# A change to a kernel

A Trainium2 kernel in raw Bass. Each change is traced through the code before it is run; then its result is given, and at the end why.

## The inputs

From the reference program:

~~~python
D_MODEL = 1024
BATCH = 1
SEQ = 256
DEPTH = 2
GRID_W = 64
CTX_LEN = 256
CONV_CH = 256
CONV_WIDTH = 31
NAT_HEADS = 4
NAT_HEAD_DIM = 64
NAT_W = NAT_HEADS * NAT_HEAD_DIM
NAT_KH = 8
NAT_KW = 16
FNET_GROUPS = 4
FNET_GROUP_DIM = 64
FNET_W = FNET_GROUPS * FNET_GROUP_DIM
GQA_Q_HEADS = 8
GQA_KV_HEADS = 2
GQA_HEAD_DIM = 64
GQA_Q_W = GQA_Q_HEADS * GQA_HEAD_DIM
GQA_KV_W = GQA_KV_HEADS * GQA_HEAD_DIM
GQA_WINDOW = 128
GQA_BLOCK = 128
ROPE_BASE = 10000.0
PEER_HEADS = 8
PEER_N_KEYS = 128
PEER_N_EXPERTS = PEER_N_KEYS * PEER_N_KEYS
PEER_TOPK = 16
PEER_D_KEY = 256
PEER_CHUNK = 128
N_BRANCH = 4
LN_EPS = 1e-5
NEG_INF = -1e30
DEEPNORM_ALPHA = (2 * DEPTH) ** 0.25
DEEPNORM_BETA = (8 * DEPTH) ** -0.25
IN_SIZES = (2 * CONV_CH, NAT_W, NAT_W, NAT_W, FNET_W, GQA_Q_W, GQA_KV_W, GQA_KV_W, N_BRANCH * D_MODEL)
IN_TOTAL = sum(IN_SIZES)
kernel_name = "hybrid_parallel_branch_peer_diffusion_block"
_drawn_inputs = setup_inputs
def setup_inputs(seed: int = 0) -> dict:
    key = jax.random.key(seed)
    ks = jax.random.split(key, 28)
    f32 = jnp.float32
    D = D_MODEL
    L = DEPTH
    def nrm(k, shape, s):
        return jax.random.normal(k, shape, f32) * s
    return {
        "x": nrm(ks[0], (BATCH, SEQ, D), 1.0),
        "c": nrm(ks[1], (BATCH, D), 1.0),
        "ctx": nrm(ks[2], (BATCH, CTX_LEN, D), 1.0),
        "c_ctx": nrm(ks[3], (D,), 1.0),
        "w_ada": nrm(ks[4], (L, D, 6 * D), D ** -0.5),
        "b_ada": nrm(ks[5], (L, 6 * D), 0.01),
        "w_in": nrm(ks[6], (L, D, IN_TOTAL), D ** -0.5),
        "b_in": nrm(ks[7], (L, IN_TOTAL), 0.01),
        "conv_w": nrm(ks[8], (L, CONV_WIDTH, CONV_CH), CONV_WIDTH ** -0.5),
        "conv_b": nrm(ks[9], (L, CONV_CH), 0.01),
        "conv_ln_g": 1.0 + nrm(ks[10], (L, CONV_CH), 0.1),
        "conv_ln_b": nrm(ks[11], (L, CONV_CH), 0.01),
        "nat_rpb": nrm(ks[12], (L, NAT_HEADS, 2 * NAT_KH - 1, 2 * NAT_KW - 1), 0.1),
        "gqa_sink": nrm(ks[13], (L, GQA_Q_HEADS), 1.0),
        "w_branch_a": nrm(ks[14], (L, CONV_CH, D), CONV_CH ** -0.5),
        "w_branch_b": nrm(ks[15], (L, NAT_W, D), NAT_W ** -0.5),
        "w_branch_c": nrm(ks[16], (L, FNET_W, D), FNET_W ** -0.5),
        "w_branch_d": nrm(ks[17], (L, GQA_Q_W, D), GQA_Q_W ** -0.5),
        "w_out": nrm(ks[18], (L, D, D), D ** -0.5 * DEEPNORM_BETA),
        "ln1_g": 1.0 + nrm(ks[19], (L, D), 0.1),
        "ln1_b": nrm(ks[20], (L, D), 0.01),
        "peer_wq": nrm(ks[21], (L, D, PEER_HEADS * PEER_D_KEY), D ** -0.5),
        "peer_k1": nrm(ks[22], (L, PEER_HEADS, PEER_N_KEYS, PEER_D_KEY // 2), (PEER_D_KEY // 2) ** -0.5),
        "peer_k2": nrm(ks[23], (L, PEER_HEADS, PEER_N_KEYS, PEER_D_KEY // 2), (PEER_D_KEY // 2) ** -0.5),
        "peer_u": nrm(ks[24], (L, PEER_N_EXPERTS, D), D ** -0.5),
        "peer_v": nrm(ks[25], (L, PEER_N_EXPERTS, D), DEEPNORM_BETA),
        "ln2_g": 1.0 + nrm(ks[26], (L, D), 0.1),
        "ln2_b": nrm(ks[27], (L, D), 0.01),
    }
def setup_inputs(seed=0):
    import zlib
    import numpy as np
    out = dict(_drawn_inputs(seed))
    spreads = {}
    factors = {'b_in': 4.754,
     'conv_b': 16.24,
     'conv_ln_b': 22.208,
     'nat_rpb': 5.342,
     'gqa_sink': 8.0,
     'ln2_b': 2.857}
    for name, (base, spread) in spreads.items():
        noise = np.random.default_rng([zlib.crc32(name.encode()), seed]).standard_normal(out[name].shape)
        drawn = base * np.exp(spread * noise) if base else spread * noise
        out[name] = __import__('jax').numpy.asarray(drawn.astype(out[name].dtype))
    for name, factor in factors.items():
        out[name] = (out[name] * factor).astype(out[name].dtype)
    return out
~~~

## The kernel

This version passes the check below. Parts that the changes do not touch are left out, as marked.

~~~python
import concourse.bass as bass
from concourse import mybir
from contextlib import ExitStack
F32 = mybir.dt.float32
BF16 = mybir.dt.bfloat16
U32 = mybir.dt.uint32
ALU = mybir.AluOpType
ACT = mybir.ActivationFunctionType
AX = mybir.AxisListType.X
D = 1024
P = 128
TOK = 256
# ... lines 13 to 18 left out
DH = 64
NAT_H, GQA_H = 4, 8
# ... lines 21 to 23 left out
KEPT = 3
# ... lines 25 to 31 left out
LOWEST = -3.0e38
C_NV, C_GQ, C_GK, C_GV, C_GATE = 8, 12, 16, 17, 18
R_ADA, R_CB, R_CG, R_CLB, R_GQ, R_CW, R_L1, R_L2, R_END = 50, 98, 100, 102, 104, 108, 170, 186, 202
GRP = 4
# ... lines 36 to 41 left out
TILE = 2 * D
# ... lines 43 to 49 left out
LAT0, CTX0, LAT1 = 0, 1, 2
class Front:
    def __init__(self, layer, stream, units, own, tiles=tuple(range(TT)), weights=None):
        self.l, self.s, self.units, self.own, self.tiles, self.weights = layer, stream, units, own, tiles, weights
        self.t0, self.nt = tiles[0], len(tiles)
# ... lines 55 to 57 left out
        self.l, self.s, self.f, self.front, self.early, self.apart = layer, stream, f, front, early, apart
UNITS_CV = [("T", 0, 0, ("cv", 0)), ("T", 0, 1, ("cv", 1)), ("T", 1, 0, ("cv", 2)), ("T", 1, 1, ("cv", 3))]
UNITS_Q = [("T", 2, 0, ("nq", 0)), ("T", 2, 1, ("nq", 1))]
UNITS_K = [("T", 3, 0, ("nk", 0)), ("T", 3, 1, ("nk", 1))]
UNITS_V = [("N", 4, 0, 0), ("N", 4, 0, 1)]
UNITS_F = [("N", 5, 1, 0), ("N", 5, 1, 1)]
UNITS_GQ = [("Q", 6, 0, ("gq", 0)), ("Q", 6, 1, ("gq", 1)), ("Q", 7, 0, ("gq", 2)), ("Q", 7, 1, ("gq", 3))]
UNITS_GKV = [("T", 8, 0, ("gk", 0)), ("V", 8, 1, 0), ("V", 8, 1, 1)]
ALL_UNITS = UNITS_CV + UNITS_Q + UNITS_K + UNITS_V + UNITS_F + UNITS_GQ + UNITS_GKV
# ... lines 67 to 69 left out
FL0 = Front(0, 0, ALL_UNITS, True)
FC0 = Front(0, 1, REST_UNITS, True)
FL1 = Front(1, 0, ALL_UNITS, True)
KV1A = Front(1, 1, UNITS_K + UNITS_V[0:1] + UNITS_GKV[0:2], False, (0,))
# ... lines 74 to 76 left out
BL1 = Back(1, 0, LAT1, FL1, True, True)
# ... lines 78 to 80 left out
ORDER = [LAT0, CTX0, LAT1]
SLACK = 2 * GRP
SCRIPT = [("ada", 0, 0, 4), ("norm", KV0), ("ada", 0, 4, 8), ("norm", FL0), ("front", KV0), ("front", FL0),
          ("back", BL0),
# ... lines 85 to 97 stand in the diff
    def __init__(self):
        self.seen, self.ready, self.done, self.limit = [], 0, 0, TT * P
    def token(self, experts):
        next(experts)
        self.done += 1
    def run(self, parts, experts, tile_ready=None):
        credit = 0.0
        for what, *args in SCRIPT:
            if what == "after":
                turn, tile, slack = args
                while self.done < turn * TOK + (tile + 1) * P + slack:
                    assert self.done < min(self.ready, self.limit)
                    self.token(experts)
                continue
            for step in parts[what](*args):
                self.seen.append(step)
                if step == TILE_READY:
                    self.ready += P
                    if tile_ready:
                        tile_ready()
                    continue
                room = min(self.ready, self.limit)
                credit = credit + SHARE[step] if self.done < room else 0.0
                while credit >= 1.0 and self.done < room:
                    self.token(experts)
                    credit -= 1.0
            if what == "residual":
                self.limit += P
class Chain:
    def __init__(self, eng, sem):
        self.eng, self.sem, self.n = eng, sem, 0
    def add(self, ins):
        self.n += 1
        ins.then_inc(self.sem, 1)
        return ins
    def wait(self):
        self.eng.wait_ge(self.sem, self.n)
    def link(self, ins):
        self.add(ins)
        self.wait()
# ... lines 138 to 154 stand in the diff
    n = dict(xnT=r.nt, u_ready=r.nt, unit=len(r.units), unit_act=act, unit_dve=len(r.units) - act)
    if r.own:
        n["unit"] += 6
        n["unit_act"] += 6
        n["h_gated"] = int(r in VECTOR_TAPS)
        if r.s == 0:
            n.update(ropemm=1, roped=1)
    return n
def build(nc, x, ctx, ccols, cols_c, w_ada, w_rows, w_in, w_gate, w_out, w_q, w_key, b_in, nat_bias, gqa_sink, peer_uv0, peer_uv1,
          ident_c, wave_c, band_c, iota_c, strip_c, out):
    es = ExitStack()
    with es:
        def sb(name, shape, dt=F32):
            return es.enter_context(nc.sbuf_tensor(name, shape, dt))
        def sem(name):
            return es.enter_context(nc.semaphore(name))
        def part(of, at, shape, dt=F32):
            n = 1
            for d_ in shape:
                n *= d_
            v = of[:, at:at + n]
            if dt != F32:
                v = v.bitcast(dt)
            if len(shape) == 2:
                v = v.rearrange("p (a b) -> p a b", a=shape[0])
            elif len(shape) == 3:
                v = v.rearrange("p (a b c) -> p a b c", a=shape[0], b=shape[1])
            return v
        ring = sb("ring", [P, SLOTS, 2 * D])
        mix = sb("mix", [P, 4 * TILE])
        uT = sb("uT", [P, KD, TOK])
        scratch = sb("scratch", [P, TT, D])
        W = sb("W", [P, NW, SLOT])
        X = sb("X", [P, 2, TT, D])
# ... lines 189 to 193 left out
        nkb_c = sb("nkb_c", [P, 2, TOK])
        gkc = sb("gkc", [P, TOK])
        nvf_c = sb("nvf_c", [P, TT, 4 * P])
        gvb_c = sb("gvb_c", [P, TT, P])
        brow = sb("brow", [P, 5 * P])
        sink = sb("sink", [P, GQA_H])
        ident = sb("ident", [P, P])
        band = sb("band", [P, TT, TOK])
# ... lines 202 to 210 left out
        stage_c = sb("stage_c", [P, 2, 2 * P])
# ... lines 212 to 217 left out
        st = sb("st", [P, 3, 12])
        qcols = sb("qcols", [P, DEPTH, 6])
        zero = sb("zero", [P, 1])
        bst = sb("bst", [P, TT, 2, 6])
        mv = sb("mv", [P, TT, 2])
        sd = sb("sd", [P, TT])
# ... lines 224 to 229 stand in the diff
        cv = part(mix, 14 * TOK, [4, TOK])
        hsq = part(mix, 14 * TOK, [2, TOK])
        hstd = part(mix, 16 * TOK, [TOK])
        nq = part(mix, 18 * TOK, [2, TOK])
        gqk = part(mix, 20 * TOK, [5, TOK])
        nkb_l = part(mix, 25 * TOK, [2, TOK])
        nvf_l = part(mix, 27 * TOK, [TT, 4 * P])
        gvb_l = part(mix, 31 * TOK, [TT, P])
        scr = scratch[:, :, :].rearrange("p t d -> p (t d)")
        t5 = part(scr, 0, [5, TOK])
        PT = part(mix, 14 * TOK, [4 * TOK])
# ... lines 241 to 272 left out
        bias = part(small, 0, [TT, NAT_H, TOK])
# ... lines 274 to 282 left out
        nkb, nvf, gvb = [nkb_l, nkb_c], [nvf_l, nvf_c], [gvb_l, gvb_c]
        PS = es.enter_context(nc.psum_tensor("PS", [P, 8 * 512], F32))
        kept_gates = nc.dram_tensor("kept_gates", [KD, P, KEPT * TOK], F32, kind="Internal").ap()
        xrows = nc.dram_tensor("xrows", [3, TT, 2, GRP, NR, 3, D // 2], BF16, kind="Internal").ap()
        def bank(i, a=0, b=512):
            return PS[:, i * 512 + a:i * 512 + b]
# ... lines 289 to 310 left out
        query_land = [sem(f"query_weights_landed{k}") for k in range(SLOTS)]
        mod_s = sem("mod_ready")
# ... lines 313 to 319 stand in the diff
                self.base = base
            def __getitem__(self, n):
                return stage[n]
            def at(self, n, v):
                return v + self.base.get(n, 0)
        at_of = {}
        reached = {}
        for what, *args in SCRIPT:
            if what == "after" or what == "ada":
                continue
            key = args[0]
            if what == "residual":
                at_of[what, key, args[1]] = At(dict(reached))
            if what != "residual" or not args[1]:
                at_of[what, key] = At(dict(reached))
            if what == "front":
                adds = front_counts(key)
# ... lines 337 to 343 stand in the diff
        dotted = sem("half_rows_dotted")
        summed = sem("halves_summed")
# ... lines 346 to 354 left out
        woven = {}
# ... lines 356 to 363 left out
        def y_of(f, tt):
            return ysb[:, :] if tt == 0 else scratch[:, 1, :] if f == CTX0 else y_second
        def s_of(s, n, e):
            return bank((6 if s == 0 and n % 2 else 2) + e)
        def exp_of(s, n):
# ... lines 369 to 374 stand in the diff
            return bank(m % (4 if m < KD else 2), 0, P)
        def query_pass(b):
            return 16 * ([c for c in OF.values() if c.apart].index(b) + 1)
        @block.sync
        def _(sp):
# ... lines 380 to 443 left out
            def back(b):
# ... lines 445 to 451 left out
                        merge_slot[j] = wtile(a["merged"], a.at("merged", 2 * j + 2), kept_gates[j],
                                              w_gate[l, j, :, TILE + 2 * P:GATE_A],
                                              w_gate[l, j, :, GATE_A + TILE + 2 * P:GATE_A + GATE_B])
                    else:
                        wtile(a["gate"], a.at("gate", 4 * j + 2), w_gate[l, j, :, 0:GATE_A])
                        if b is BL0:
                            rtile()
                        wtile(a["gate"], a.at("gate", 4 * j + 4), w_gate[l, j, :, GATE_A:GATE_A + GATE_B])
# ... lines 460 to 472 left out
                for t in range(8):
                    wtile(a["wo"], a.at("wo", KD + 2 * t + 2), w_q[l, t])
                    if t == 2:
                        sp.wait_ge(a["xnT"], a.at("xnT", TT))
                        sp.dma_start(scr, w_key[l]).then_inc(a["kT_land"], 16)
            def early(b):
                a, before = at_of["early", b], at_of["back", BC0]
                sp.wait_ge(before["sel_s"], before.at("sel_s", 2 * TT))
                sp.dma_start(bias[:, :, :, :], nat_bias[1]).then_inc(bias_s, 16)
# ... lines 482 to 487 stand in the diff
                    sp.wait_ge(a["x_new"], a.at("x_new", tt + 1))
# ... lines 489 to 495 stand in the diff
            sp.wait_ge(out_s, 16 * TT)
        @block.gpsimd
        def _(pool):
# ... lines 499 to 505 left out
            G.memset(zero[:, :], 0.0).then_inc(set_up, 1)
            pool.wait_ge(set_up, 7)
            def ada(l, lo, hi):
                for i in range(lo, hi):
                    yield "ada"
            def norm(r):
                for tt in r.tiles:
                    yield "ln"
            def front(r):
# ... lines 515 to 541 left out
            def back(b):
# ... lines 543 to 570 left out
                    for half in range(2):
                        yield "wq"
# ... lines 573 to 578 stand in the diff
            weave = woven["pool"] = Weave()
            asked = [0]
# ... lines 581 to 598 left out
            def ask_ahead():
# ... lines 600 to 602 left out
            def experts():
# ... lines 604 to 610 stand in the diff
            tiles, landed = [0], [0] * NW
            def arrived(transfers=1):
# ... lines 613 to 631 left out
            def ada(l, lo, hi):
# ... lines 633 to 665 left out
                    yield from transposes(a, at_of["norm", r], r.tiles)
# ... lines 667 to 694 left out
                        for _ in transposes(at_of["front", FL0], at_of["norm", FL0], FL0.tiles, (6, 0)):
# ... lines 696 to 867 left out
                def scores(tt, c):
                    n = 4 * tt + c
                    pe.wait_ge(a["wo_s"], a.at("wo_s", base + 16 * tt + 4 * c + 4))
                    if n == 0:
                        pe.wait_ge(a["x_mid"], a.at("x_mid", TT))
                    if n >= 2:
                        pe.wait_ge(a["sc_s"], a.at("sc_s", n - 1))
                    for j in range(4):
                        last = T.matmul(bank(4 + c % 2, j * P, (j + 1) * P), qT[:, c % 2, j, tt * P:(tt + 1) * P],
                                        keys[:, 4 * c + j, :], start=True, stop=True)
                    last.then_inc(a["sc_ps"], 1)
# ... lines 879 to 915 left out
            def back(b):
                a, l, s = at_of["back", b], b.l, b.s
                nk = 4 if s == 0 else 2
                def scores(n):
                    br, c, qt = JOBS[n]
                    before = 2 if s == 0 else 1
                    if n >= before:
                        pe.wait_ge(a["sm"], a.at("sm", n - before + 1))
                    rows_ = [slice(e * DH, (e + 1) * DH) for e in range(2)]
                    of_q = (nq, gqk)[br]
                    if br == 0:
                        ks = [nkb[st_][:, c, :] for st_ in ((0, 1) if s == 0 else (1,))]
                    else:
                        ks = [gqk[:, 4, :], gkc[:, :]] if s == 0 else [gkc[:, :]]
                    for m, k_ in enumerate(ks):
                        for e in range(2):
                            last = T.matmul(s_of(s, n, e)[:, m * TOK:(m + 1) * TOK], of_q[rows_[e], c, qt * P:(qt + 1) * P],
                                            k_[rows_[e], :], start=True, stop=True)
                    last.then_inc(a["S"], 1)
                def transposed(n):
                    pe.wait_ge(a["pn"], a.at("pn", n + 1))
                    if n >= 1:
                        pe.wait_ge(a["pts"], a.at("pts", n))
                    for e in range(2):
                        for q in range(nk):
                            to = bank((4, 0)[e], q * P, (q + 1) * P) if s == 0 else bank(4, (2 * e + q) * P, (2 * e + q + 1) * P)
                            last = T.matmul(to, exp_of(s, n)[:, e, q * P:(q + 1) * P], stage_c[:, n % 2, e * P:(e + 1) * P],
                                            start=True, stop=True)
                    last.then_inc(a["ptp"], 1)
                def values(n):
                    br, c, qt = JOBS[n]
                    pe.wait_ge(a["pts"], a.at("pts", n + 1))
                    if n >= 1:
                        pe.wait_ge(a["y"], a.at("y", n))
                    for q in range(nk):
                        st_ = (0, 0, 1, 1)[q] if s == 0 else 1
                        for e in range(2):
                            if br == 0:
                                v_ = nvf[st_][:, q % 2, (2 * c + e) * DH:(2 * c + e + 1) * DH]
                            else:
                                v_ = gvb[st_][:, q % 2, e * DH:(e + 1) * DH]
                            last = T.matmul(PS[e * DH:(e + 1) * DH, 5 * 512:5 * 512 + P], v_,
# ... lines 958 to 965 stand in the diff
                        transposed(n - 2)
                    ahead = n - len(JOBS) - s
                    if not b.early and 0 <= ahead < 2:
# ... lines 969 to 971 left out
                    if n >= 3:
                        values(n - 3)
                    if s == 1 and n + 1 < len(JOBS):
# ... lines 975 to 981 stand in the diff
                        yield from conv(a)
                    pe.wait_ge(a["ya"], a.at("ya", 1))
                    yield from gates(a, begun[0])
# ... lines 985 to 1054 left out
                for q in range(8):
                    if q == 7:
                        pe.wait_ge(a["sel"], a.at("sel", 1))
                        T.transpose(bank(4, 0, P), isel[:, 0, :], ident[:, :])
                        T.transpose(bank(4, P, 2 * P), ts[:, :, :].rearrange("p h k -> p (h k)"), ident[:, :])\
                            .then_inc(a["selT"], 1)
# ... lines 1061 to 1066 stand in the diff
                r0, r1, r2 = row_banks(f, tt)
                row(r0, mod[:, l, s, 40:48]).then_inc(a["rows2"], 1)
# ... lines 1069 to 1079 left out
            def experts():
# ... lines 1081 to 1120 left out
            for s_ in range(2):
                for k in range(KD):
                    last = T.matmul(bank(6 * s_ + k // 4, (k % 4) * P, (k % 4 + 1) * P),
# ... lines 1124 to 1130 stand in the diff
            act.wait_ge(first, 16 * 4)
            act.wait_ge(set_up, 7)
            A(silu_c[:, :, 0:2], cc[:, :, :], ACT.Silu).then_inc(silu_s, 1)
            for s_ in range(2):
                act.wait_ge(crow_p, s_ + 1)
                A(crow[:, s_, :], two(6 * s_), ACT.Copy).then_inc(crow_s, 1)
            def ada_copy(l, i, pb):
# ... lines 1138 to 1140 left out
                A(stage_c[:, i % 2, :], bank(pb, 0, 2 * P), ACT.Copy).then_inc(ada_c, 1)
            def ada(l, lo, hi):
# ... lines 1143 to 1145 left out
            def norm(r):
# ... lines 1147 to 1284 left out
                def scores(tt, c):
                    act.wait_ge(a["sc_ps"], a.at("sc_ps", 4 * tt + c + 1))
                    if not tt and c >= 2:
                        act.wait_ge(a["top"], a.at("top", c - 1))
                    to = segs_b[:, 4 * c:4 * c + 4, :].rearrange("p g n -> p (g n)") if tt else segs_a[:, c % 2, :]
                    A(to, bank(4 + c % 2), ACT.Copy).then_inc(a["sc_s"], 1)
# ... lines 1291 to 1354 left out
            def back(b):
                a, l, s = at_of["back", b], b.l, b.s
                w = 2 * TOK if s == 0 else TOK
                def exps(n):
                    br, c, qt = JOBS[n]
                    q, ex = n % 3, exp_of(s, n)
                    act.wait_ge(a["sm"], a.at("sm", n + 1))
                    for e in range(2):
                        last = A(ex[:, e, :], ex[:, e, :], ACT.Exp, bias=st[:, q, 4 + e:5 + e],
                                 accum_out=st[:, q, 6 + e:7 + e])
                    if br:
                        last = A(st[:, q, 8:10], st[:, q, 8:10], ACT.Exp)
                    last.then_inc(a["exp"], 1)
                def probs(n):
                    act.wait_ge(a["ptp"], a.at("ptp", n + 1))
                    if n >= 1:
                        act.wait_ge(a["O"], a.at("O", n))
                    if s == 0:
                        A(PT[:, 0:w], bank(4), ACT.Copy)
                        A(PT[:, w:2 * w], bank(0), ACT.Copy).then_inc(a["pts"], 1)
                    else:
                        A(PT[:, 0:2 * w], bank(4), ACT.Copy).then_inc(a["pts"], 1)
                def outputs(n):
                    br, c, qt = JOBS[n]
                    act.wait_ge(a["O"], a.at("O", n + 1))
# ... lines 1380 to 1386 stand in the diff
                        probs(n - 2)
                    if n >= 3:
                        outputs(n - 3)
# ... lines 1390 to 1413 left out
                for u in range(21):
                    yield "wq"
                    if u < 16:
                        act.wait_ge(a["wo"], a.at("wo", KD + u + 1))
                        A(qT[:, u // 4 % 2, u % 4, :], bank(2 + u % 2, 0, TOK), ACT.Copy).then_inc(a["wo_s"], 1)
# ... lines 1419 to 1422 left out
                    if u >= 4 and (u % 4 == 1 and u < 16 or u == 16):
# ... lines 1424 to 1426 left out
                        for tt in range(TT):
                            act.wait_ge(a["sc_ps"], a.at("sc_ps", 2 * c + tt + 1))
                            A(segs[:, c % 2, tt, :], bank(4 + tt), ACT.Copy).then_inc(a["sc_s"], 1)
                    yield "wq"
                for q in range(8):
                    if q == 7:
# ... lines 1433 to 1438 stand in the diff
                    if q == 1:
                        spread(at_of["residual", f, tt], 0, 1)
                    yield "res"
            def experts():
                for q, f in enumerate(ORDER):
# ... lines 1444 to 1451 left out
                    for n in range(TOK):
# ... lines 1453 to 1458 left out
                        if k == GRP - 1:
                            act.wait_ge(summed, q * NG + g + 1)
                            A(ge[:, g % 2, :], hdot[:, g % 2, :], ACT.Gelu).then_inc(gelu_s, 1)
                            if g + 2 < NG:
                                x_rows(g + 2)
                            if g % NR == NR - 1:
# ... lines 1465 to 1469 left out
                                if f == CTX0 and tt:
                                    for parity in range(2):
                                        act.wait_ge(kept_s[parity], 8 * KD)
# ... lines 1473 to 1479 stand in the diff
            ch = Chain(dve, dch_s)
            def stats(srcs, inc, t0=0):
                for t, src in enumerate(srcs):
                    for q in range(2):
                        ch.add(V.bn_stats(bst[:, t0 + t, q, :], src[:, q * 512:(q + 1) * 512]))
                ch.wait()
# ... lines 1486 to 1538 left out
            def convolve(r):
# ... lines 1540 to 1544 left out
                V.tensor_tensor(hpad[:, :, half:half + TOK], cv[:, 0:2, :], cv[:, 2:4, :], ALU.mult).then_inc(a["h_gated"], 1)
                dve.wait_ge(a["h_gated"], a.at("h_gated", 1))
                for t in range(TAPS):
                    for c in range(2):
                        tap = cols[:, r.l, R_CW + 2 * t + c:R_CW + 2 * t + c + 1]
                        if t:
                            dve.wait_ge(dch_s, ch.n - 1)
                            ins = V.scalar_tensor_tensor(hacc[:, c, :], hpad[:, c, t:t + TOK], tap, hacc[:, c, :], ALU.mult, ALU.add)
# ... lines 1553 to 1571 left out
                yield from normed_rows(at_of["norm", r], r.s, 0, r.tiles)
# ... lines 1573 to 1720 left out
            def merge(a):
                for j in range(KD):
                    kept = W[:, merge_slot[j], 0:KEPT * TOK].rearrange("p (g t) -> p g t", g=KEPT)
                    for m in range(2):
# ... lines 1725 to 1730 left out
                        ins = V.tensor_tensor(mT[:, j, :], mT[:, j, :], prod[:, m, :] if m else kept[:, 0, :], ALU.add)
# ... lines 1732 to 1736 left out
            def back(b):
# ... lines 1738 to 1742 left out
                def bounded(n):
# ... lines 1744 to 1750 left out
                    for e in range(2):
                        if s == 0:
                            m_ = bias[:, qt, 2 * c + e, :] if br == 0 else band[:, qt, :]
                            ch.add(V.tensor_tensor_reduce(out=ex[:, e, 0:TOK], in0=s_of(s, n, e)[:, 0:TOK], in1=m_,
                                                          accum_out=st[:, q, e:e + 1], **go))
                        ch.add(V.tensor_tensor_reduce(out=ex[:, e, w - TOK:w], in0=s_of(s, n, e)[:, w - TOK:w], in1=none,
                                                      accum_out=st[:, q, 2 + e:3 + e], **go))
# ... lines 1758 to 1764 left out
                        V.tensor_tensor(st[:, q, 8:10], of_c, st[:, q, 4:6], ALU.add).then_inc(a["sm"], 1)
                    else:
                        V.tensor_scalar(st[:, q, 4:6], st[:, q, 2:4], -1.0, None, ALU.mult).then_inc(a["sm"], 1)
                def normed(n):
                    br, c, qt = JOBS[n]
                    q, d = n % 3, n % 2
                    dve.wait_ge(a["exp"], a.at("exp", n + 1))
                    if n >= 2:
                        dve.wait_ge(a["ptp"], a.at("ptp", n - 1))
                    if br:
                        ch.link(V.tensor_tensor(st[:, q, 6:8], st[:, q, 6:8], st[:, q, 8:10], ALU.add))
                    ch.link(V.reciprocal(st[:, q, 10:12], st[:, q, 6:8]))
                    for e in range(2):
                        last = V.tensor_scalar(stage_c[:, d, e * P:(e + 1) * P], ident[:, :], st[:, q, 10 + e:11 + e], None,
                                               ALU.mult)
                        if e:
# ... lines 1781 to 1787 stand in the diff
                        normed(n - 1)
                    if b is BL0:
# ... lines 1790 to 1934 left out
            def apart(b, a):
# ... lines 1936 to 1950 left out
                def normed(tt):
                    spread(a, 2 * tt + 1, 1, tt)
                    normalised(scratch[:, tt, :], X[:, s, tt, :], tt).then_inc(a["xn"], 1)
# ... lines 1954 to 2001 left out
                ch.link(V.tensor_copy(i16f[:, SEG:2 * SEG, :], i16[:, SEG:2 * SEG, :]))
                if b.early:
# ... lines 2004 to 2009 stand in the diff
                q = ORDER.index(f)
# ... lines 2011 to 2020 left out
                own = at_of["residual", f, tt]
                dve.wait_ge(a["stat"], own.at("stat", 1))
                dve.wait_ge(a["rows2"], a.at("rows2", 3 * tt + 2))
                V.scalar_tensor_tensor(y_of(f, tt), y_of(f, tt), mv[:, 0, 0:1], two(r1), ALU.subtract, ALU.mult).then_inc(a["y_scaled"], 1)
# ... lines 2025 to 2030 left out
            def experts():
                for q, f in enumerate(ORDER):
                    for n in range(TOK):
# ... lines 2034 to 2042 left out
                        if k == GRP - 1:
                            dve.wait_ge(dotted, 2 * (q * TOK + n + 1))
                            V.reduce_sum(hdot[:, g % 2, :], hcol[:, g % 2, :, :], AX).then_inc(summed, 1)
# ... lines 2046 to 2049 left out
                            V.tensor_tensor(zcol[:, g % 2, :, NR - 1:NR].rearrange("p k a -> p (k a)"), ge[:, g % 2, :],
                                            gT[:, f % 2, at:at + (GRP - 1) * NR + 1:NR], ALU.mult).then_inc(w_s, 1)
# ... lines 2052 to 2054 left out
            for l in range(DEPTH):
                ch.add(V.tensor_scalar(qcols[:, l, 0:2], cols[:, l, 4:6], SCALE, None, ALU.mult))
                ch.add(V.tensor_scalar(qcols[:, l, 2:6], cols[:, l, R_GQ:R_GQ + 4], SCALE, None, ALU.mult))
# ... lines 2058 to 2064 stand in the diff
    import numpy as np
    f = np.float32
    t = np.arange(TOK)
    w = 2 * np.pi * ((t[:, None] * t[None, :]) % TOK) / TOK
    both = np.stack([np.cos(w), np.sin(w)])
# ... lines 2070 to 2072 left out
    norm = 1.0 / np.sqrt(TOK * DH)
# ... lines 2074 to 2092 left out
    band = np.where(np.abs(t[:, None] - t[None, :]) <= 128, 0.0, -1e30)
# ... lines 2094 to 2109 left out
    per = {n: [] for n in ("cols_c", "w_in", "w_gate", "w_out", "w_q", "w_key", "nat_bias")}
    t = np.arange(TOK)
    row, col = t // GRID_W, t % GRID_W
# ... lines 2113 to 2120 left out
        own = np.concatenate([w[:, 0:C_GQ * P], gq, w[:, C_GK * P:C_GATE * P]], axis=1)
        per["w_in"].append(tiles(own, 2 * P))
        gates = w[:, C_GATE * P:].reshape(KD, P, NB, KD, P)
        heads = inputs["w_branch_d"][l].reshape(2, 4, DH, D).transpose(1, 0, 2, 3).reshape(4 * P, D)
# ... lines 2125 to 2146 left out
    both = np.concatenate([inputs["c"], inputs["c_ctx"][None]], axis=0)
# ... lines 2148 to 2166 left out
~~~

## The check

Each version is built for the chip and then run in the instruction-level simulator with its race detector on. The run must end, and the outputs must be finite and agree with the reference within bounds. A version can fail by a data race, a semaphore race, a deadlock, NaN or inf, wrong values, a read of memory that it has not written, or a refusal by the build. The simulator fills memory that was never written with NaN and refuses most reads of bytes that still belong to an earlier tile.

## Change 1, to the kernel above

~~~diff
--- before.py
+++ after.py
@@ -85,13 +85,13 @@
           ("norm", FC0), ("front", FC0), ("back", BC0),
           ("after", 0, 0, SLACK), ("residual", LAT0, 0), ("after", 0, 1, SLACK), ("residual", LAT0, 1),
           ("norm", FL1), ("front", FL1), ("early", BL1),
-          ("after", 1, 0, SLACK), ("residual", CTX0, 0), ("norm", KV1A), ("front", KV1A),
+          ("after", 1, 0, SLACK), ("residual", CTX0, 0), ("norm", KV1A), ("front", KV1A), ("part", BL1),
           ("after", 1, 1, 0), ("residual", CTX0, 1),
           ("norm", KV1B), ("front", KV1B), ("back", BL1),
           ("after", 2, 0, SLACK), ("residual", LAT1, 0), ("after", 2, 1, 0), ("residual", LAT1, 1)]
 SHARE = {"ada": 1.0, "ln": 1.5, "unit": 0.9, "fft": 0.9, "rope": 1.2, "job": 2.0, "conv": 1.3, "gate": 1.1, "out": 0.9,
          "sum": 1.5, "rows": 2.5, "wq": 0.95, "sel": 2.5, "res": 2.0,
-         "late": 2.4}
+         "late": 2.4, "part": 1.2}
 TILE_READY = "tile ready"
 LATE = 8
 class Weave:
@@ -138,17 +138,19 @@
 def attention_jobs():
     return [(br, c, qt) for br, pairs in ((0, NAT_H // 2), (1, GQA_H // 2)) for c in range(pairs) for qt in range(TT)]
 JOBS = attention_jobs()
+GROUPS = 3
 NORM_COUNTS = dict(stat=1, std=1, xn=TT)
 TURN_COUNTS = dict(xnT=TT, u_ready=TT)
 LN_COUNTS = {**NORM_COUNTS, **TURN_COUNTS}
 CONV_COUNTS = dict(conv_done=1, cmean=1, csq=1, cvar=1, cstd=1, cnorm=1, ya=1)
+PART_COUNTS = dict(pS=12, psm=12, pexp=12, pptp=12, ppts=12, pO=12, py=12)
 EARLY_COUNTS = dict(CONV_COUNTS, gate=32, sig=32, half=2 * KD, part=KD)
 BACK_COUNTS = dict(S=12, sm=12, exp=12, pn=12, ptp=12, pts=12, O=12, y=12, gate=32, merged=32, macc=KD, wo=24, wo_s=24, resT=TT, rsum=TT, rowp=2,
                    x_mid=TT, urow=TT, xread=TT, xsplit=TT, xs0=48, xs1=48, kT_land=16, sc_ps=8, sc_s=8, top=4, tsub=TT,
                    texp=TT, sel=TT, selT=TT, sel_s=2 * TT, idx=0, idxT=0, **{**LN_COUNTS, "stat": 2, "std": 2})
 RES_COUNTS = dict(stat=1, std=1, rows2=3, y_mixed=1, y_scaled=1, x_new=1)
 def back_counts(b):
-    n = {**BACK_COUNTS, "gate": 16, "merged": 16} if b.early else {**BACK_COUNTS, **CONV_COUNTS, "sig": 32}
+    n = {**BACK_COUNTS, "gate": 16, "merged": 16, **{k: GROUPS for k in ("S", "sm", "exp", "pn", "ptp", "pts", "O", "y")}} if b.early else {**BACK_COUNTS, **CONV_COUNTS, "sig": 32}
     return {**n, "wo": TT * KD + 32, "wo_s": TT * KD + 32, "stat": 4, "std": 4, "kT_land": 0, "idx": 1, "idxT": 1} if b.apart else n
 def front_counts(r):
     act = sum(u[0] in "TQ" for u in r.units)
@@ -224,6 +226,9 @@
         eps = sb("eps", [P, 1])
         hsum = sb("hsum", [P, 2, HEADS])
         yb = part(mix, 0, [10, TOK])
+        exA = part(scratch[:, :, :].rearrange("p t d -> p (t d)"), 0, [2, 3 * P])
+        stage_f = stage_c[:, :, :].rearrange("p a b -> p (a b)")
+        MA, SA, MB, NM, DA, AL, SB, DS, SK, CR, CA = [stage_f[:, k * 24:(k + 1) * 24] for k in range(11)]
         fs = part(mix, 6 * TOK, [2, 2, TOK])
         prod = part(mix, 10 * TOK, [2, TOK])
         hacc = part(mix, 12 * TOK, [2, TOK])
@@ -313,7 +318,7 @@
         lrow_s = sem("layer_rows_landed")
         bias_s = sem("bias_landed")
         dch_s = sem("vector_chain")
-        names = list(dict.fromkeys([*NORM_COUNTS, *front_counts(FL0), *EARLY_COUNTS, *BACK_COUNTS, *RES_COUNTS]))
+        names = list(dict.fromkeys([*NORM_COUNTS, *front_counts(FL0), *EARLY_COUNTS, *PART_COUNTS, *BACK_COUNTS, *RES_COUNTS]))
         stage = {n: sem(n) for n in names}
         class At:
             def __init__(self, base):
@@ -337,7 +342,7 @@
             elif what == "back":
                 adds = back_counts(key)
             else:
-                adds = {"norm": dict(NORM_COUNTS, xn=key.nt) if what == "norm" else None, "early": EARLY_COUNTS, "residual": RES_COUNTS}[what]
+                adds = {"norm": dict(NORM_COUNTS, xn=key.nt) if what == "norm" else None, "early": EARLY_COUNTS, "part": PART_COUNTS, "residual": RES_COUNTS}[what]
             for n, c_ in adds.items():
                 reached[n] = reached.get(n, 0) + c_
         expert_land = [sem(f"expert_rows_landed{k}") for k in range(SLOTS)]
@@ -369,6 +374,14 @@
             if s:
                 return part(scr, n % 3 * 2 * TOK, [2, TOK])
             return part(scr, n % 3 * D, [2, 2 * TOK]) if n % 3 < 2 else part(ysb, 0, [2, 2 * TOK])
+        def late_exps(g):
+            return part(mix, 14 * TOK, [8, P]) if g == 2 else part(scr, g * D, [8, P])
+        def first_part(n):
+            br, c, qt = JOBS[n]
+            return yb[:, (2, 6)[br] + c, qt * P:(qt + 1) * P]
+        def group_out(g):
+            at = (2, 6, 8)[g]
+            return yb[:, at:at + 2, :].rearrange("p c t -> p (c t)")
         def x_bank(q, n):
             return 2 * (n % 2) if ORDER[q] == LAT1 and n >= P else 0
         def out_bank(m):
@@ -482,6 +495,8 @@
                 for j in range(KD):
                     wtile(a["gate"], a.at("gate", 4 * j + 2), w_gate[b.l, j, :, 0:TILE + 2 * P])
                     wtile(a["gate"], a.at("gate", 4 * j + 4), w_gate[b.l, j, :, GATE_A:GATE_A + TILE + 2 * P])
+            def part_(b):
+                pass
             def residual(f, tt):
                 if f == LAT1:
                     a = at_of["residual", f]
@@ -489,7 +504,7 @@
                     sp.dma_start(out[0, tt * P:(tt + 1) * P], X[:, 0, tt, :]).then_inc(out_s, 16)
             for dst, src in [(cc[:, :, :], ccols), (ident[:, :], ident_c), (cols[:, :, :], cols_c), (strips[:, :], strip_c)]:
                 sp.dma_start(dst, src).then_inc(first, 16)
-            parts = dict(ada=ada, norm=norm, front=front, early=early, back=back, residual=residual)
+            parts = dict(ada=ada, norm=norm, front=front, early=early, part=part_, back=back, residual=residual)
             for what, *args in SCRIPT:
                 if what != "after":
                     parts[what](*args)
@@ -573,6 +588,9 @@
                 for q in range(8):
                     yield "sel"
                 yield TILE_READY
+            def part_(b):
+                for n in range(6 * len(JOBS)):
+                    yield "part"
             def residual(f, tt):
                 for q in range(3):
                     yield "res"
@@ -604,7 +622,7 @@
                 while True:
                     ask_ahead()
                     yield
-            weave.run(dict(ada=ada, norm=norm, front=front, early=early, back=back, residual=residual), experts(), ask_ahead)
+            weave.run(dict(ada=ada, norm=norm, front=front, early=early, part=part_, back=back, residual=residual), experts(), ask_ahead)
         @block.tensor
         def _(pe):
             T = nc.tensor
@@ -958,8 +976,11 @@
                                             PT[:, (e * nk + q) * P:(e * nk + q + 1) * P], start=(q == 0), stop=(q == nk - 1))
                     last.then_inc(a["O"], 1)
                 begun = []
-                scores(0)
-                for n in range(len(JOBS) + 3):
+                if b.early:
+                    yield from attend(a)
+                else:
+                    scores(0)
+                for n in range(0 if b.early else len(JOBS) + 3):
                     if s == 0 and n + 1 < len(JOBS):
                         scores(n + 1)
                     if 2 <= n < len(JOBS) + 2:
@@ -975,7 +996,7 @@
                         scores(n + 1)
                     yield "job"
                 if b.early:
-                    pe.wait_ge(a["y"], a.at("y", len(JOBS)))
+                    pe.wait_ge(a["y"], a.at("y", GROUPS))
                     yield from merge(a)
                 else:
                     if b is not BL0:
@@ -1061,6 +1082,83 @@
                         pe.wait_ge(a["sel_s"], a.at("sel_s", 2))
                     yield "sel"
                 yield TILE_READY
+            def halves():
+                return [slice(e * DH, (e + 1) * DH) for e in range(2)]
+            def part_(b):
+                a = at_of["part", b]
+                for n, (br, c, qt) in enumerate(JOBS):
+                    of_q = (nq, gqk)[br]
+                    if n:
+                        pe.wait_ge(a["psm"], a.at("psm", n))
+                    for e, r_ in enumerate(halves()):
+                        q_ = of_q[r_, c, qt * P:(qt + 1) * P]
+                        own, ctx_ = (nkb_l[r_, c, :], nkb_c[r_, c, 0:P]) if br == 0 else (gqk[r_, 4, :], gkc[r_, 0:P])
+                        T.matmul(bank(2 + e, 0, TOK), q_, own, start=True, stop=True)
+                        last = T.matmul(bank(2 + e, TOK, TOK + P), q_, ctx_, start=True, stop=True)
+                    last.then_inc(a["pS"], 1)
+                    yield "part"
+                    yield "part"
+                    yield "part"
+                    pe.wait_ge(a["pexp"], a.at("pexp", n + 1))
+                    if n:
+                        pe.wait_ge(a["py"], a.at("py", n))
+                    for e in range(2):
+                        for q in range(3):
+                            last = T.transpose(bank(4 + e, q * P, (q + 1) * P), exA[:, e, q * P:(q + 1) * P], ident[:, :])
+                    last.then_inc(a["pptp"], 1)
+                    yield "part"
+                    yield "part"
+                    pe.wait_ge(a["ppts"], a.at("ppts", n + 1))
+                    for e in range(2):
+                        for q in range(3):
+                            st_, at = ((0, 0), (0, 1), (1, 0))[q]
+                            if br == 0:
+                                v_ = nvf[st_][:, at, (2 * c + e) * DH:(2 * c + e + 1) * DH]
+                            else:
+                                v_ = gvb[st_][:, at, e * DH:(e + 1) * DH]
+                            last = T.matmul(bank(4 + e, 3 * P, 3 * P + DH), PT[:, (e * 3 + q) * P:(e * 3 + q + 1) * P], v_,
+                                            start=(q == 0), stop=(q == 2))
+                    last.then_inc(a["pO"], 1)
+                    yield "part"
+                pe.wait_ge(a["py"], a.at("py", len(JOBS)))
+            def attend(a):
+                def scores(g):
+                    for n in range(4 * g, 4 * g + 4):
+                        br, c, qt = JOBS[n]
+                        for e, r_ in enumerate(halves()):
+                            at = n % 4 * P
+                            k_ = nkb_c[r_, c, P:TOK] if br == 0 else gkc[r_, P:TOK]
+                            last = T.matmul(bank(2 + 2 * g + e, at, at + P), (nq, gqk)[br][r_, c, qt * P:(qt + 1) * P], k_,
+                                            start=True, stop=True)
+                    last.then_inc(a["S"], 1)
+                def transposed(g):
+                    pe.wait_ge(a["pn"], a.at("pn", g + 1))
+                    for m in range(8):
+                        last = T.transpose(bank(2 + 2 * g + m // 4, m % 4 * P, (m % 4 + 1) * P), late_exps(g)[:, m, :], ident[:, :])
+                    last.then_inc(a["ptp"], 1)
+                def values(g):
+                    pe.wait_ge(a["pts"], a.at("pts", g + 1))
+                    if g == 2:
+                        pe.wait_ge(a["y"], a.at("y", 1))
+                    for m in range(4):
+                        n = 4 * g + m
+                        br, c, qt = JOBS[n]
+                        T.matmul(bank(g % 2, m * P, (m + 1) * P), first_part(n), ident[:, :], start=True, stop=False)
+                        for e in range(2):
+                            v_ = nvf_c[:, 1, (2 * c + e) * DH:(2 * c + e + 1) * DH] if br == 0 else gvb_c[:, 1, e * DH:(e + 1) * DH]
+                            last = T.matmul(PS[e * DH:(e + 1) * DH, g % 2 * 512 + m * P:g % 2 * 512 + (m + 1) * P], v_,
+                                            late_exps(g)[:, 2 * m + e, :], start=False, stop=True)
+                    last.then_inc(a["O"], 1)
+                for g in range(GROUPS):
+                    scores(g)
+                transposed(0)
+                transposed(1)
+                values(0)
+                transposed(2)
+                values(1)
+                values(2)
+                for n in range(len(JOBS) + 3):
+                    yield "job"
             def residual(f, tt):
                 a = at_of["residual", f]
                 l, s = OF[f].l, OF[f].s
@@ -1124,7 +1222,7 @@
                                     silu_c[:, k, s_:s_ + 1].to_broadcast([P, P]), ident[:, :], start=True, stop=True)
                 last.then_inc(crow_p, 1)
             woven["pe"] = Weave()
-            woven["pe"].run(dict(ada=ada, norm=norm, front=front, early=early, back=back, residual=residual), experts())
+            woven["pe"].run(dict(ada=ada, norm=norm, front=front, early=early, part=part_, back=back, residual=residual), experts())
         @block.scalar
         def _(act):
             A = nc.scalar.activation
@@ -1380,7 +1478,9 @@
                     A(yb[:, (2, 6)[br] + c, qt * P:(qt + 1) * P], bank(5, 0, P), ACT.Copy).then_inc(a["y"], 1)
                 f_ = at_of["front", b.front]
                 act.wait_ge(f_["h_gated"], f_.at("h_gated", 1))
-                for n in range(len(JOBS) + 3):
+                if b.early:
+                    yield from attend(a)
+                for n in range(0 if b.early else len(JOBS) + 3):
                     if n < len(JOBS):
                         exps(n)
                     if 2 <= n < len(JOBS) + 2:
@@ -1433,6 +1533,62 @@
                         chosen(b, a, 0, 4)
                     yield "sel"
                 yield TILE_READY
+            def part_(b):
+                a, f_ = at_of["part", b], at_of["front", b.front]
+                act.wait_ge(f_["h_gated"], f_.at("h_gated", 1))
+                def kept(n):
+                    act.wait_ge(a["pO"], a.at("pO", n + 1))
+                    for e in range(2):
+                        last = A(first_part(n)[:, e * DH:(e + 1) * DH], bank(4 + e, 3 * P, 3 * P + DH), ACT.Copy)
+                    last.then_inc(a["py"], 1)
+                for n in range(len(JOBS)):
+                    yield "part"
+                    if n:
+                        kept(n - 1)
+                    yield "part"
+                    act.wait_ge(a["psm"], a.at("psm", n + 1))
+                    for e in range(2):
+                        last = A(exA[:, e, :], exA[:, e, :], ACT.Exp, bias=st[:, 0, 4 + e:5 + e], accum_out=SA[:, 2 * n + e:2 * n + e + 1])
+                    last.then_inc(a["pexp"], 1)
+                    yield "part"
+                    yield "part"
+                    act.wait_ge(a["pptp"], a.at("pptp", n + 1))
+                    for e in range(2):
+                        last = A(PT[:, e * 3 * P:(e + 1) * 3 * P], bank(4 + e, 0, 3 * P), ACT.Copy)
+                    last.then_inc(a["ppts"], 1)
+                    yield "part"
+                    yield "part"
+                kept(len(JOBS) - 1)
+            def attend(a):
+                def exps(g):
+                    c0 = 8 * g
+                    act.wait_ge(a["sm"], a.at("sm", g + 1))
+                    A(AL[:, c0:c0 + 8], DA[:, c0:c0 + 8], ACT.Exp)
+                    if g:
+                        A(SK[:, c0:c0 + 8], DS[:, c0:c0 + 8], ACT.Exp)
+                    for m in range(8):
+                        last = A(late_exps(g)[:, m, :], bank(2 + 2 * g + m % 2, m // 2 * P, (m // 2 + 1) * P), ACT.Exp,
+                                 bias=NM[:, c0 + m:c0 + m + 1], accum_out=SB[:, c0 + m:c0 + m + 1])
+                    last.then_inc(a["exp"], 1)
+                def probs(g):
+                    act.wait_ge(a["ptp"], a.at("ptp", g + 1))
+                    for h in range(2):
+                        last = A(late_exps(g)[:, 4 * h:4 * h + 4, :].rearrange("p m k -> p (m k)"), bank(2 + 2 * g + h), ACT.Copy)
+                    last.then_inc(a["pts"], 1)
+                def outputs(g):
+                    act.wait_ge(a["O"], a.at("O", g + 1))
+                    A(group_out(g), bank(g % 2), ACT.Copy).then_inc(a["y"], 1)
+                exps(0)
+                exps(1)
+                probs(0)
+                exps(2)
+                probs(1)
+                outputs(0)
+                probs(2)
+                outputs(1)
+                outputs(2)
+                for n in range(len(JOBS) + 3):
+                    yield "job"
             def residual(f, tt):
                 a = at_of["residual", f]
                 for q in range(3):
@@ -1473,7 +1629,7 @@
                                 A(y_of(f, tt), two(6), ACT.Copy).then_inc(y_out, 1)
                         yield
             woven["act"] = Weave()
-            woven["act"].run(dict(ada=ada, norm=norm, front=front, early=early, back=back, residual=residual), experts())
+            woven["act"].run(dict(ada=ada, norm=norm, front=front, early=early, part=part_, back=back, residual=residual), experts())
         @block.vector
         def _(dve):
             V = nc.vector
@@ -1781,7 +1937,9 @@
                             last.then_inc(a["pn"], 1)
                         else:
                             ch.add(last)
-                for n in range(len(JOBS) + 3):
+                if b.early:
+                    yield from attend(a)
+                for n in range(0 if b.early else len(JOBS) + 3):
                     if n < len(JOBS):
                         bounded(n)
                     if 1 <= n <= len(JOBS):
@@ -2004,6 +2162,63 @@
                     yield from selection(a, 1, isel)
                 split(1)
                 yield "rows"
+            def part_(b):
+                a = at_of["part", b]
+                dve.wait_ge(bias_s, 16 * (b.l + 1))
+                none = zero[:, 0:1].to_broadcast([P, P])
+                go = dict(scale=1.0, scalar=LOWEST, op0=ALU.add, op1=ALU.max)
+                for n, (br, c, qt) in enumerate(JOBS):
+                    yield "part"
+                    dve.wait_ge(a["pS"], a.at("pS", n + 1))
+                    if n:
+                        dve.wait_ge(a["pptp"], a.at("pptp", n))
+                    for e in range(2):
+                        m_ = bias[:, qt, 2 * c + e, :] if br == 0 else band[:, qt, :]
+                        ch.add(V.tensor_tensor_reduce(out=exA[:, e, 0:TOK], in0=bank(2 + e, 0, TOK), in1=m_,
+                                                      accum_out=st[:, 0, e:e + 1], **go))
+                        ch.add(V.tensor_tensor_reduce(out=exA[:, e, TOK:TOK + P], in0=bank(2 + e, TOK, TOK + P), in1=none,
+                                                      accum_out=st[:, 0, 2 + e:3 + e], **go))
+                    ch.wait()
+                    ch.link(V.tensor_tensor(MA[:, 2 * n:2 * n + 2], st[:, 0, 0:2], st[:, 0, 2:4], ALU.max))
+                    V.tensor_scalar(st[:, 0, 4:6], MA[:, 2 * n:2 * n + 2], -1.0, None, ALU.mult).then_inc(a["psm"], 1)
+                    for q in range(5):
+                        yield "part"
+            def attend(a):
+                def bounded(g):
+                    of = slice(8 * g, 8 * g + 8)
+                    dve.wait_ge(a["S"], a.at("S", g + 1))
+                    for e in range(2):
+                        ch.add(V.reduce_max(MB[:, 8 * g + e:8 * g + 8:2],
+                                            bank(2 + 2 * g + e).rearrange("p (m k) -> p m k", m=4), AX))
+                    ch.wait()
+                    ch.link(V.tensor_tensor(MB[:, of], MB[:, of], MA[:, of], ALU.max))
+                    if g:
+                        heads = sink[:, :].rearrange("p (e c) -> p c e", e=2)[:, 2 * g - 2:2 * g, :].unsqueeze(2).to_broadcast([P, 2, 2, 2])
+                        as4 = lambda t: t[:, of].rearrange("p (c q e) -> p c q e", c=2, q=2)
+                        ch.link(V.tensor_tensor(as4(MB), as4(MB), heads, ALU.max))
+                        ch.add(V.tensor_tensor(as4(DS), heads, as4(MB), ALU.subtract))
+                    ch.add(V.tensor_scalar(NM[:, of], MB[:, of], -1.0, None, ALU.mult))
+                    V.tensor_tensor(DA[:, of], MA[:, of], MB[:, of], ALU.subtract).then_inc(a["sm"], 1)
+                def normed(g):
+                    of = slice(8 * g, 8 * g + 8)
+                    dve.wait_ge(a["exp"], a.at("exp", g + 1))
+                    ch.link(V.tensor_tensor(CA[:, of], AL[:, of], SA[:, of], ALU.mult))
+                    ch.link(V.tensor_tensor(CR[:, of], CA[:, of], SB[:, of], ALU.add))
+                    if g:
+                        ch.link(V.tensor_tensor(CR[:, of], CR[:, of], SK[:, of], ALU.add))
+                    ch.link(V.reciprocal(CR[:, of], CR[:, of]))
+                    ch.link(V.tensor_tensor(CA[:, of], AL[:, of], CR[:, of], ALU.mult))
+                    ch.add(V.tensor_tensor(late_exps(g), late_exps(g), CR[:, of].unsqueeze(2).to_broadcast([P, 8, P]), ALU.mult))
+                    parts_ = group_out(g).rearrange("p (m d) -> p m d", m=8)
+                    V.tensor_tensor(parts_, parts_, CA[:, of].unsqueeze(2).to_broadcast([P, 8, DH]), ALU.mult).then_inc(a["pn"], 1)
+                bounded(0)
+                bounded(1)
+                normed(0)
+                bounded(2)
+                normed(1)
+                normed(2)
+                for n in range(len(JOBS) + 3):
+                    yield "job"
             def residual(f, tt):
                 a = at_of["residual", f]
                 l, s = OF[f].l, OF[f].s
@@ -2058,7 +2273,7 @@
                 ch.add(V.tensor_scalar(cols[:, l, C_GATE:R_ADA], cols[:, l, C_GATE:R_ADA], 0.5, None, ALU.mult))
             ch.wait()
             woven["dve"] = Weave()
-            woven["dve"].run(dict(ada=ada, norm=norm, front=front, early=early, back=back, residual=residual), experts())
+            woven["dve"].run(dict(ada=ada, norm=norm, front=front, early=early, part=part_, back=back, residual=residual), experts())
         assert woven["pe"].seen == woven["act"].seen == woven["dve"].seen == woven["pool"].seen
 INPUTS = ["x", "ctx", "b_in", "gqa_sink"]
 def shape_constants():
~~~

### Trace

1. The hunks in order.
- SCRIPT gains `("part", BL1)` after front KV1A; SHARE gains `"part": 1.2`.
- `GROUPS = 3`; `PART_COUNTS` gives seven semaphores 12 each; `back_counts` for an early back gives S, sm, exp, pn, ptp, pts, O, y the value 3.
- `exA` is scratch floats 0..767; `MA`..`CA` are eleven 24-float fields of stage_c (264 of 512 floats).
- `names` and `adds` learn the new part. `late_exps`, `first_part` and `group_out` are views of scr, mix at 14*TOK, and yb.
- SP: empty `part_`. Pool: 72 yields.
- PE, ACT, DVE: `part_` (banks 2 to 5) and `attend` (banks 0 to 7). The old job loop runs zero trips when `b.early`. PE waits y at 3 before merge.

2. Yield agreement. JOBS has 4 + 8 = 12 entries, so Pool yields 72. PE yields 3+2+1 = 6 per job. ACT yields before `kept`, before `exp`, twice after it, and twice after the copy: 6. DVE yields 1+5. In `attend` all three yield 15 "job" steps, as the old loop did. The final `seen` assertion holds for these parts.

3. Does part stall against woven expert tokens? In slots: PE scores 0, DVE 1, ACT exp 2, PE transposes 3, ACT copy 4, PE values 5, ACT `kept` in slot 1 of the next job. PE transposes of job n wait py at n, produced by ACT in slot 1 of job n. Every wait points to an earlier slot. For job 11 the last `kept` comes after the sixth yield, and PE waits py at 12 there. No cycle.

4. Token budget. `after 1,0,SLACK` reaches 256+128+8 = 392. The room is min(ready 512, limit 640) = 512. The residual, norm and front add a few, and part adds about 86, which stays below 512. Even at the room no token is forced.

5. Part, PSUM. Expert x banks are 0 and 1 for CTX0 (`x_bank` gives 0) and y uses `two(6)`, so 2 to 5 are apart from them. Scores fill 0..383 of banks 2,3; PE waits psm n before rewriting, and DVE's `ch.wait()` precedes psm. Banks 4,5 hold transposes 0..383 and O in 384..447. O for job n follows ppts n+1; the transposes of n+1 follow py n+1. No engine pair meets in a bank.

6. Who protects the first scores? Part reads `nkb_c[.., 0:P]` and writes banks 2,3 with no wait at n = 0. The old `back` likewise called `scores(0)` directly after front KV1B, reading nkb_c. That only shows where a front's tail would need a wait; the tail lines are left out. The printed code does not contradict a wait there, so this stays an open, unseen dependence.

7. Part, SBUF. DVE rewrites exA and st[:,0] for n after pptp n; PE waited pexp for that job, so ACT's bias reads are over. PT is written after pptp n+1, and its previous reads by PE come before pO, which precedes py. PT overlays cv and hstd: ACT waits h_gated, and conv's DVE work precedes psm on DVE. exA ends at 768, while `y_of(CTX0, 1)` is scratch[:,1,:], from 1024. The bias is waited with `bias_s, 16 * (b.l + 1)` = 32.

8. Could kept-gate stores still be reading exA's bytes? ACT waits `kept_s[parity], 8 * KD` before writing the scratch y, which suggests the staging is in scratch. Norm KV1A writes scratch tile 0 before part on DVE, and would need the same wait. Its lines are left out, as is the staging's address; nothing printed places it over yb or PT.

9. Part arithmetic. Three key blocks, own 0, own 1, context 0, match `((0,0),(0,1),(1,0))`. PT blocks are [key, query], so O is [query, 64]. `kept` puts head e at columns e*64. For group 0, c*256+qt*128 = m*128, agreeing with `group_out`; groups 1 and 2 start at yb 6 and 8.

10. Attend arithmetic. Scores for job m, head e sit in bank 2+2g+e at m*128; exps reads `bank(2+2g+m%2, m//2*P)` into index 2m+e. MB, SB, AL and SA use column 8g+2m+e. MB = max(late, MA, sink); the denominator is AL*SA+SB(+SK); the old part is scaled by AL/denominator. The sink view (c, q, e) takes c 0..1 for g=1 and 2..3 for g=2. The algebra is the full softmax.

11. PSUM accumulation. `first_part` times ident with start=True writes 128 partitions and clears the bank's bits. The Trainium skill's PSUM page says bits are cleared but data kept, and later writes without the flag add where the bit is set. Both 64-partition matmuls then add to their halves. The next m clears bits of finished columns only. Correct.

12. Attend order. PE: S0 S1 S2 T0 T1 V0 T2 V1 V2. ACT: e0 e1 p0 e2 p1 o0 p2 o1 o2. DVE: b0 b1 n0 b2 n1 n2. T0 needs n0, which needs e0; p0 then frees e2 (sm 3 from b2); n2 needs e2; T2 needs n2; V2 needs y 1 from o0, which follows V0. No wait circles. Final values are 3 each, equal to `GROUPS`.

13. Attend hazards. T(g) overwrites score banks after pn, hence after ACT's exps. In-place copies wait ptp. Outputs overwrite first_part after O. V2 reuses bank 0 after y 1. ACT reads NM and DS after sm, whose increment is on the later DA op; VectorE is strict FIFO per the TensorE page of the skill. The DVE's own dependent ops are linked, as same-engine read-after-write requires. DS only feeds ACT.

14. New bank use: scores(1) writes banks 4,5 at once, where formerly 2,3,6,7 were written so early. It rests on the same front tail as step 6.

15. Operands. The 4-D `as4` views have three free dimensions, which `s3s3d3` allows if its three are free ones. MB's strided slice has 4 elements, matching the [P,4,128] reduce. Transposes are fp32 into fp32 PSUM.

16. Stage fields must live from part through residual CTX0 1, norm and front KV1B. Printed writers of stage_c are ada and the attention jobs; neither runs there. The printed yb and nq/gqk users do not intervene. Hidden waits in back on the old count of 12 cannot be checked; the printed PE one was changed.

17. Weighing: no printed line yields a fault. The riskiest new access is part's early use of scratch, stage_c and banks 2 to 5 beside experts; pS, psm, pexp, pptp, ppts, pO, py order it. The remaining risk is the unseen front tail and unseen aliases. A pass is forecast.

Verdict before the run: it passes the check (chance of passing: 73 in 100).

### Result

The version passed the check. It also gave the right result on a Trainium2 chip.

## Why change 1 passed

A near version failed with a data race:

~~~text
PsumBankConflict: PSUM bank conflict (core 0): PE WRITE(PS) and the earlier PE WRITE(PS) both use PSUM bank 2, partitions 0-31, and nothing orders them: the earlier instruction is PE instruction #5203 and engine PE is only synchronized with PE instructions through #5202. PSUM collision: two Tensor Engine matmuls from different row tiles (stationary operands at SBUF partitions 0 and 64, tiling mode 64x128) write the same PSUM bank quadrant (partitions 0-127 and 0-127) without ordering. The PE array runs different row tiles of one tiling mode concurrently; on trn2 this is NRT error 1004 (PSUM_COLLISION) at 4 or more fp32 columns per matmul and silently wrong sums at 1-2 columns.
[cut]
~~~

From that version to this one:

~~~diff
--- before.py
+++ after.py
@@ -1127,7 +1127,7 @@
                         br, c, qt = JOBS[n]
                         for e, r_ in enumerate(halves()):
-                            at = n % 2 * TOK + e * P
+                            at = n % 4 * P
                             k_ = nkb_c[r_, c, P:TOK] if br == 0 else gkc[r_, P:TOK]
-                            last = T.matmul(bank(2 + n // 2, at, at + P), (nq, gqk)[br][r_, c, qt * P:(qt + 1) * P], k_,
+                            last = T.matmul(bank(2 + 2 * g + e, at, at + P), (nq, gqk)[br][r_, c, qt * P:(qt + 1) * P], k_,
                                             start=True, stop=True)
                     last.then_inc(a["S"], 1)
@@ -1568,5 +1568,5 @@
                         A(SK[:, c0:c0 + 8], DS[:, c0:c0 + 8], ACT.Exp)
                     for m in range(8):
-                        last = A(late_exps(g)[:, m, :], bank(2 + 2 * g + m // 4, m % 4 * P, (m % 4 + 1) * P), ACT.Exp,
+                        last = A(late_exps(g)[:, m, :], bank(2 + 2 * g + m % 2, m // 2 * P, (m // 2 + 1) * P), ACT.Exp,
                                  bias=NM[:, c0 + m:c0 + m + 1], accum_out=SB[:, c0 + m:c0 + m + 1])
                     last.then_inc(a["exp"], 1)
@@ -2188,7 +2188,7 @@
                     of = slice(8 * g, 8 * g + 8)
                     dve.wait_ge(a["S"], a.at("S", g + 1))
-                    for h in range(2):
-                        ch.add(V.reduce_max(MB[:, 8 * g + 4 * h:8 * g + 4 * h + 4],
-                                            bank(2 + 2 * g + h).rearrange("p (m k) -> p m k", m=4), AX))
+                    for e in range(2):
+                        ch.add(V.reduce_max(MB[:, 8 * g + e:8 * g + 8:2],
+                                            bank(2 + 2 * g + e).rearrange("p (m k) -> p m k", m=4), AX))
                     ch.wait()
                     ch.link(V.tensor_tensor(MB[:, of], MB[:, of], MA[:, of], ALU.max))
~~~

The easiest place to break is `attend`'s `scores(g)`. Its two heads use `halves()`, so their stationary operands start at SBUF partitions 0 and 64: two row tiles. The PSUM page of the Trainium skill and the message give the deciding rule: different row tiles may not write one PSUM bank at the same time. PE queue order is not enough.

The near version wrote `bank(2 + n // 2, at, at + P)` with `at = n % 2 * TOK + e * P`. Jobs 0 and 1 therefore put both heads in bank 2, in separate columns, with no wait between them. The message names bank 2 and partitions 0 and 64; the pair is likely one head's matmul followed by the other's.

This version writes `bank(2 + 2 * g + e, at, at + P)` with `at = n % 4 * P`. Head 0 has banks 2, 4, 6 and head 1 has 3, 5, 7, so each bank sees one row tile while a group is scored. The readers follow: `exps` takes `m % 2` as the bank and `m // 2` as the block, and `reduce_max` writes every second column of `MB`. Later transposes into these banks wait on `pn`. `part_` likewise uses `bank(2 + e, ...)`. The pairs in `values` write different partition halves from full-height operands: column tiles, which may share a bank.

The trace in hindsight. The forecast was right. Step 10 decided the indexing: "sit in bank 2+2g+e at m*128", with readers that agree. It did not draw the reason for that layout. Steps 5 and 10 never asked whether two PE matmuls from partitions 0 and 64 share a bank; step 5 closed with "No engine pair meets in a bank", which leaves PE against PE open. That was the nearest real risk, and the `+ e` in the bank number closes it. Steps 6, 8, 14 and 16 rested on left-out lines: the front's tail, the staging address and hidden waits. The passing check, with its race detector, settles these doubts for the simulator; the chip run adds a right result.

To carry over. When a change adds or repacks matmuls whose stationary operands start at different SBUF partitions, such as 0 and 64, list the PSUM bank of each one and check that different row tiles of one tiling mode get different banks or bank quadrants, or have a wait or an explicit drain between them. Disjoint columns and PE queue order do not suffice.
